# A change to a kernel

A Trainium2 kernel in Tile for eight cores. Each change is traced through the code before it is run; then its result is given, and at the end why.

## The inputs

From the reference program:

~~~python
D_MODEL = 1024
BATCH = 1
SEQ = 1024
DEPTH = 1
GRID_W = 64
CTX_LEN = 256
MIX_WIDTH = D_MODEL
POOL_WIDTH = MIX_WIDTH // 2
S5_WIDTH = MIX_WIDTH - POOL_WIDTH
POOL_WINDOWS = (2, 4, 8, 16)
N_POOL_GROUPS = len(POOL_WINDOWS)
POOL_CH = POOL_WIDTH // N_POOL_GROUPS
S5_GROUP = 16
S5_GROUPS = S5_WIDTH // S5_GROUP
S5_STATE = 64
D_FF = 2816
N_MOD = 9
EPS = 1e-6
DT_MIN = 1e-3
DT_MAX = 1e-1
kernel_name = "hybrid_pool_s5_macaron_dit_layer"
_drawn_inputs = setup_float32
def setup_float32(seed: int = 0) -> dict:
    key = jax.random.key(0)
    ks = jax.random.split(key, 24)
    f32 = jnp.float32
    D, F, G, P = D_MODEL, D_FF, S5_GROUPS, S5_STATE
    nrm = lambda k, shape, s: jax.random.normal(k, shape, f32) * s
    n_idx = jnp.arange(P, dtype=f32)
    log_dt = jax.random.uniform(ks[14], (DEPTH, 2, G), f32, math.log(DT_MIN), math.log(DT_MAX))
    return {
        "x": nrm(ks[0], (BATCH, SEQ, D), 1.0),
        "c": nrm(ks[1], (BATCH, D), 1.0),
        "ctx": nrm(ks[2], (BATCH, CTX_LEN, D), 1.0),
        "c_ctx": nrm(ks[3], (D,), 1.0),
        "norm_g": 1.0 + nrm(ks[4], (DEPTH, 3, D), 0.02),
        "w_ada": nrm(ks[5], (DEPTH, D, N_MOD * D), 0.5 * D ** -0.5),
        "b_ada": nrm(ks[6], (DEPTH, N_MOD * D), 0.01),
        "ffn_w1": nrm(ks[7], (DEPTH, 2, D, F), D ** -0.5),
        "ffn_w3": nrm(ks[8], (DEPTH, 2, D, F), D ** -0.5),
        "ffn_w2": nrm(ks[9], (DEPTH, 2, F, D), F ** -0.5),
        "w_in": nrm(ks[10], (DEPTH, D, MIX_WIDTH), D ** -0.5),
        "pool_w": nrm(ks[11], (DEPTH, N_POOL_GROUPS, POOL_CH, POOL_CH), POOL_CH ** -0.5),
        "pool_scale": 1.0 + nrm(ks[12], (DEPTH, POOL_WIDTH), 0.02),
        "s5_a_re": -0.5 + nrm(ks[13], (DEPTH, 2, G, P), 0.01),
        "s5_a_im": math.pi * n_idx + nrm(ks[15], (DEPTH, 2, G, P), 0.01),
        "s5_log_dt": log_dt,
        "s5_b_re": nrm(ks[16], (DEPTH, G, P, S5_GROUP), (2.0 * S5_GROUP) ** -0.5),
        "s5_b_im": nrm(ks[17], (DEPTH, G, P, S5_GROUP), (2.0 * S5_GROUP) ** -0.5),
        "s5_c_re": nrm(ks[18], (DEPTH, 2, G, S5_GROUP, P), (2.0 * P) ** -0.5),
        "s5_c_im": nrm(ks[19], (DEPTH, 2, G, S5_GROUP, P), (2.0 * P) ** -0.5),
        "s5_d": nrm(ks[20], (DEPTH, S5_WIDTH), 1.0),
        "s5_w_glu": nrm(ks[21], (DEPTH, S5_WIDTH, S5_WIDTH), S5_WIDTH ** -0.5),
        "w_out": nrm(ks[22], (DEPTH, MIX_WIDTH, D), MIX_WIDTH ** -0.5),
        "final_g": 1.0 + nrm(ks[23], (D,), 0.02),
    }
def setup_float32(seed=0):
    import zlib
    import numpy as np
    out = dict(_drawn_inputs(seed))
    spreads = {}
    factors = {'ctx': 64.0,
     'c_ctx': 64.0,
     'norm_g': 8.0,
     'b_ada': 5.814,
     'pool_scale': 70.92,
     's5_a_re': 64.0,
     's5_a_im': 51.872,
     's5_log_dt': 63.64,
     's5_b_re': 64.0,
     's5_b_im': 64.0,
     's5_c_re': 64.0,
     's5_c_im': 64.0,
     'final_g': 25.312,
     's5_d': 3.399,
     's5_w_glu': 4.553}
    for name, (base, spread) in spreads.items():
        noise = np.random.default_rng([zlib.crc32(name.encode()), seed]).standard_normal(out[name].shape)
        drawn = base * np.exp(spread * noise) if base else spread * noise
        out[name] = __import__('jax').numpy.asarray(drawn.astype(out[name].dtype))
    for name, factor in factors.items():
        out[name] = (out[name] * factor).astype(out[name].dtype)
    return out
def setup_inputs():
    return {k: jnp.asarray(v).astype(jnp.bfloat16) for k, v in setup_float32(0).items()}
~~~

## The kernel

This version passes the check below. Parts that the changes do not touch are left out, as marked.

~~~python
import math
import numpy as np
import ml_dtypes
from concourse import mybir
import concourse.bass as bass
from concourse.replica_groups import PhysicalAddress, get_dma_mask_from_physical, logical_to_physical_core_id
AF = mybir.ActivationFunctionType
ALU = mybir.AluOpType
AX = mybir.AxisListType
BF = mybir.dt.bfloat16
F32 = mybir.dt.float32
G = [list(range(8))]
ALL8 = ("core_a", "core_b", "hbm")
MAGIC = 12582912.0
TWO_PI = 6.283184
EPS = 1e-6
UP = [(0, 256), (256, 384), (640, 384), (1024, 384)]
DN = [(0, 2), (2, 3), (5, 3), (8, 3)]
def input_shard_spec():
    return {
        "x": (None, ALL8[:2], None),
        "ctx": (None, ALL8[:2], None),
# ... lines 23 to 37 left out
def _win(n, w):
    lo = w // 2
    hi = w - 1 - lo
    m = np.zeros((n, n))
    for t in range(n):
        a, b = max(t - lo, 0), min(t + hi + 1, n)
        m[t, a:b] = 1.0 / (b - a)
    return m
def _pool_table():
    t = np.zeros((4, 128, 192), np.float32)
    for k, w in enumerate((2, 4, 8, 16)):
        wr, wc = _win(16, w), _win(64, w)
        for p in range(128):
            for R in range(8):
                t[k, p, R * 16:R * 16 + 16] = wr[:, 2 * R + p // 64]
            t[k, p, 128:192] = wc[:, p % 64]
    return t.reshape(512, 192)
def _bc(ap, axis, n):
    ap = ap.unsqueeze(axis)
    shape = list(ap.shape)
    shape[axis] = n
    return ap.to_broadcast(shape)
def kernel(tc, ins, outs):
    nc = tc.nc
    out = outs[0]
    V, S, P, T = nc.vector, nc.scalar, nc.gpsimd, nc.tensor
    ET = mybir.EngineType
    def mask_to(src_phys, dst_phys):
        return get_dma_mask_from_physical(src_phys, dst_phys)
    def ppair(cc, out_ap, in_ap, sem):
        n = 0
        for arm in tc.SwitchCoreId([ET.Pool], n=128):
            me = arm.logical
            peer = me - me % 8 + ((me % 8) ^ 1)
            pp = logical_to_physical_core_id(peer, arm.node_id_4, trn_type="TRN2")
            pa = PhysicalAddress.from_phys(pp)
            mask = mask_to(arm.pa.phys, pp)
            n = bin(mask).count("1")
            cc.remote_dma(out_ap, in_ap, remote_sem=sem, pid=pa.pnc, routing_id=pa.rid, dma_engine_mask=mask)
        return n
    stream_no = [0]
    def stream():
        stream_no[0] += 1
        return "s%d" % stream_no[0]
    def pair_send(dst, src):
        with tc.collective(replica_groups=G, shared_outs=[dst], sems=1, stream=stream()) as cc:
            (recv,) = cc.sems
            n = ppair(cc, dst, src, recv)
            cc.wait_inc(recv, n, acquire=[dst])
    def all_gather(dst, src):
        with tc.collective(replica_groups=G, shared_outs=[dst], sems=1, stream=stream()) as cc:
            (recv,) = cc.sems
            cc.remote_dma_broadcast_einops(dst, src, remote_sem=recv, repeat="R p f -> S p R f")
            cc.wait_inc(recv, 16, acquire=[dst])
    def all_to_all(dst, src):
        with tc.collective(replica_groups=G, shared_outs=[dst], sems=1, stream=stream()) as cc:
            (recv,) = cc.sems
            cc.remote_dma_broadcast_einops(dst, src, remote_sem=recv, rearrange="R p S f -> S p R f")
            cc.wait_inc(recv, 16, acquire=[dst])
# ... lines 97 to 99 left out
    steps_d = nc.inline_tensor(np.tile(steps, (128, 1)), name="steps_c")
    with tc.sbuf_pool(name="sb", bufs=1) as sb, tc.psum_pool(name="ps", bufs=2) as ps, \
            tc.manual_schedule(engines={ET.PE, ET.Activation, ET.DVE, ET.SP}):
        def t_(shape, dt, name, tag=None):
            return sb.tile(shape, dt, name=name, tag=tag or name)
        cnt = [0]
        def p_(tag, shape=(128, 512), dt=F32):
            cnt[0] += 1
            return ps.tile(list(shape), dt, name="p%s%d" % (tag, cnt[0]), tag=tag)
        def act_set(n):
            S.preload_act_table_set(n)
        LNEXP, SILU, GELU = "natural_log_exp_and_others", "silu_and_others", "gelu_apprx_tanh_and_others"
        def rsqrt_(o, i, e=EPS, eng=V):
            eng.tensor_scalar(out=o, in0=i, scalar1=e, scalar2=None, op0=ALU.add)
            P.tensor_tensor(out=o, in0=o, in1=mhalf[:].to_broadcast(list(o.shape)), op=ALU.pow)
        def dep(a, b):
            tc.add_manual_dep(a.ins, b.ins.name, mybir.DependencyInfo(mybir.DependencyClass.Sync, mybir.DependencyReason.DATA), reason="pace")
        wq = []
        def ld(o, i, after=None, depth=2):
            d = nc.sync.dma_start(out=o, in_=i)
            if len(wq) >= depth:
                dep(d, wq[-depth])
            if after is not None:
                dep(d, after)
            wq.append(d)
        def rows(ap, o, n):
            return ap.rearrange("(k p) f -> p k f", p=128)[:, o:o + n, :]
        def cols(ap, o, n):
            return ap.rearrange("(k p) f -> p k f", p=128)[:, :, o:o + n]
        def w2_slice(w2p, m):
            for i, (o, n) in enumerate(DN[:len(w2p)]):
                if o <= m < o + n:
                    return w2p[i][:, m - o, :]
        act_set(SILU)
        ident = t_([128, 128], BF, "ident")
# ... lines 135 to 148 left out
        w2a = [t_([128, n, 1024], BF, "w2a%d" % i, "wC%d" % i) for i, (o, n) in enumerate(DN)]
        pt = [t_([128, n, 1024], BF, "pt%d" % i, "wD%d" % i) for i, (o, n) in enumerate(DN[:3])]
        D = nc.sync.dma_start
# ... lines 152 to 157 left out
        S.dma_start(out=x_own[:], in_=ins["x"][0, bass.ds(ja * 128, 128), :])
        S.dma_start(out=x_oth[:], in_=ins["x"][0, bass.ds((1 - ja) * 128, 128), :])
# ... lines 160 to 185 left out
        Yt = t_([128, 2, 2, 2, 17, 2, 16], BF, "Yt")
# ... lines 187 to 201 left out
        S.activation(out=sc[:], in_=ccol[:], func=AF.Silu)
        vt = t_([128, 114], F32, "vt")
        mod = t_([128, 72, 2], F32, "mod")
        red, parts = [], []
        def ada_part(c0, n, nm):
            pp = p_("c", (128, n, 2))
            for i in range(n):
                T.matmul(pp[:, i, :], wada[:, (c0 + i) * 128:(c0 + i + 1) * 128], sc[:], start=True, stop=True)
            part = t_([128, n * 2], F32, "part" + nm)
            parts.append(V.tensor_copy(part[:], pp[:].rearrange("p a b -> p (a b)")))
            every = t_([128, 8, n * 2], F32, "every" + nm)
            all_gather(every[:], part[:])
            def fin():
                red.append(V.tensor_reduce(out=mod[:, c0:c0 + n, :].rearrange("p a b -> p (a b)"), in_=every[:].rearrange("p r x -> p x r"), axis=AX.X, op=ALU.add))
                V.tensor_add(mod[:, c0:c0 + n, :], mod[:, c0:c0 + n, :], _bc(vt[:, c0:c0 + n], 2, 2))
            return fin
# ... lines 218 to 221 left out
        junk2 = t_([128, 1024], BF, "junk2")
        rs = t_([128, 3], F32, "rs")
        S.activation(out=junk[:], in_=x_own[:], func=AF.Square, scale=1.0 / 32, accum_out=ss[:, 0:1])
        rsqrt_(rs[:, 0:1], ss[:, 0:1], eng=P)
        V.scalar_tensor_tensor(out=junk2[:], in0=x_oth[:], scalar=1.0 / 1024, in1=x_oth[:], op0=ALU.mult, op1=ALU.mult, accum_out=ss[:, 1:2])
        rsqrt_(rs[:, 1:2], ss[:, 1:2], eng=P)
        S.activation(out=junk[0:64, :], in_=x_ctx[:], func=AF.Square, scale=1.0 / 32, accum_out=ss[0:64, 2:3])
        P.tensor_scalar(out=rs[0:64, 2:3], in0=ss[0:64, 2:3], scalar1=EPS, scalar2=None, op0=ALU.add)
        P.tensor_tensor(out=rs[0:64, 2:3], in0=rs[0:64, 2:3], in1=mhalf[0:64, :], op=ALU.pow)
        xn_own = t_([128, 1024], BF, "xn_own")
        xn_oth = t_([128, 1024], BF, "xn_oth")
        xn_ctx = t_([64, 1024], BF, "xn_ctx")
# ... lines 234 to 239 left out
        V.tensor_scalar(out=xn_own[:], in0=x_own[:], scalar1=rs[:, 0:1], scalar2=None, op0=ALU.mult)
        V.tensor_scalar(out=xn_oth[:], in0=x_oth[:], scalar1=rs[:, 1:2], scalar2=None, op0=ALU.mult)
        V.tensor_scalar(out=xn_ctx[:], in0=x_ctx[:], scalar1=rs[0:64, 2:3], scalar2=None, op0=ALU.mult)
# ... lines 243 to 270 left out
        V.scalar_tensor_tensor(out=A1[:], in0=mod[:, 8:16, :], scalar=1.0, in1=_bc(vt[:, 72:80], 2, 2), op0=ALU.add, op1=ALU.mult)
# ... lines 272 to 281 left out
        xT = t_([128, 8, 160], F32, "xT")
        BT = t_([128, 2, 2, 2, 4, 128], BF, "BT")
        Mt = t_([128, 2, 7, 128], BF, "Mt")
        rc = t_([128, 4, 80], F32, "rc")
        rsn = t_([128, 2, 4, 80], F32, "rsn")
# ... lines 287 to 290 left out
        def xs_(ri, d, q, a, n):
            return Xt[:, ri, d, q, a:a + n].rearrange("p t g c -> p (t g c)")
        def ys_(ri, d, q, a, n):
            return Yt[:, ri, d, q, a:a + n].rearrange("p t g c -> p (t g c)")
        lastp = []
        def s5_tables():
# ... lines 297 to 320 left out
            def frac(u, r):
                V.tensor_scalar(out=r, in0=u, scalar1=MAGIC, scalar2=MAGIC, op0=ALU.add, op1=ALU.subtract)
                V.tensor_sub(u, u, r)
            frac(un[:], rnd[:])
            def en_pow(n):
                V.tensor_tensor(out=en[:, :, n + 1:2 * n + 1], in0=en[:, :, 1:n + 1], in1=en[:, :, n:n + 1].to_broadcast([128, 4, n]), op=ALU.mult)
# ... lines 327 to 380 left out
            def outer(dst, dst_ri, d, pw_r, pw_i, v_r, v_i, n, op):
                e = (dst_ri + 2 * d) % 2
                t1 = t_([128, 2, 17, 16], F32, "t1_%d%d%d" % (n, d, dst_ri), ("x_own", "t1b")[e])
                t2 = t_([128, 2, 17, 16], F32, "t2_%d%d%d" % (n, d, dst_ri), ("x_oth", "t2b")[e])
                V.tensor_tensor(out=t1[:, :, 0:n, :], in0=_bc(pw_r, 3, 16), in1=_bc(v_r, 2, n), op=ALU.mult)
                V.tensor_tensor(out=t2[:, :, 0:n, :], in0=_bc(pw_i, 3, 16), in1=_bc(v_i, 2, n), op=ALU.mult)
                for g, eng in ((1, P), (0, V)):
                    h = slice(64 * g, 64 * g + 64)
                    for q in range(2):
                        i = eng.tensor_tensor(out=dst[h, dst_ri, d, q, :, g, :], in0=t1[h, q, 0:n, :], in1=t2[h, q, 0:n, :], op=op)
                        if g:
                            lastp.append(i)
# ... lines 393 to 414 left out
            for d in range(2):
# ... lines 416 to 419 left out
                yield
                outer(Yt, 1, d, yr, yi, cTi[:, d], cTn[:, d], 17, ALU.add)
                yield
        def s5_bt(d, q):
            bp = p_("c", (128, 8, 128), BF)
            for ri in range(2):
                for s in range(4):
                    T.transpose(bp[:, ri * 4 + s, :], Xt[:, ri, d, q, 4 * s:4 * s + 4].rearrange("p t g c -> p (t g c)"), ident[:])
            S.copy(BT[:, d, q].rearrange("p r s m -> p (r s) m"), bp[:])
        def s5_m(q):
            m0 = p_("d", (128, 4, 128))
            m1 = p_("d", (128, 4, 128))
            T.matmul(m0[:, 0, :], ident[:], dg[:, q, :], start=True, stop=False)
            for qq in range(4):
                for ri in range(2):
                    T.matmul(m0[32 * qq:32 * qq + 32, 0, 32 * qq:128], xs_(ri, 0, q, 15, 1), ys_(ri, 0, q, 0, 4 - qq), start=False, stop=False, tile_position=(0, 32 * qq))
                    T.matmul(m0[32 * qq:32 * qq + 32, 0, 0:32 * qq + 32], xs_(ri, 1, q, 0, 1), ys_(ri, 1, q, 16 - qq, qq + 1), start=False, stop=(ri == 1), tile_position=(0, 32 * qq))
            for d in range(1, 4):
                for ri in range(2):
# ... lines 439 to 441 left out
            V.tensor_copy(Mt[:, q, 0:4, :], m0[:])
            S.copy(Mt[:, q, 4:7, :], m1[:, 0:3, :])
        def pool_tables():
            for R in range(8):
                for h in range(2):
                    i = P.tensor_tensor(out=w2_slice(pt, R)[:, 512 * h:512 * h + 512].rearrange("p (r c) -> p r c", c=64),
                                        in0=_bc(ptab[:, R * 16 + 8 * h:R * 16 + 8 * h + 8], 2, 64), in1=_bc(ptab[:, 128:192], 1, 8), op=ALU.mult)
                    dep(i, lastp[-1])
        tabs = s5_tables()
        next(tabs)
        def up(w1p, w3p, rhs, n, act, cb=None, hold=None):
            for i, (o, wd) in enumerate(UP):
                for mm in range(wd // 128):
                    m = o // 128 + mm
                    p1 = p_("a")
                    p3 = p_("b")
                    for k in range(8):
                        T.matmul(p1[:, 0:n], w1p[i][:, k, mm * 128:(mm + 1) * 128], rhs[:, k, :], start=(k == 0), stop=(k == 7))
                    for k in range(8):
                        T.matmul(p3[:, 0:n], w3p[i][:, k, mm * 128:(mm + 1) * 128], rhs[:, k, :], start=(k == 0), stop=(k == 7))
                    sg = sb.tile([128, 320], BF, name="sg%d" % cnt[0], tag="sg%d" % (m % 2))
                    S.activation(out=sg[:, 0:n], in_=p1[:, 0:n], func=AF.Silu)
                    mi = V.tensor_mul(act[:, m, :], sg[:, 0:n], p3[:, 0:n])
                    if hold is not None:
                        hold.append(mi)
                    if cb:
                        cb(m)
        fin2 = []
        def cb(m):
            next(tabs, 1)
            if m in (6, 7):
                s5_bt(0, m - 6)
            if m in (9, 10):
                s5_bt(1, m - 9)
            if m == 9:
                fin2.append(ada_part(16, 56, "2"))
        act1 = t_([128, 11, 320], BF, "act1", "act")
        up(wA, wB, hT[:], 320, act1[:], cb)
        for _ in tabs:
            pass
        pool_tables()
        act_set(LNEXP)
        wout = [t_([128, n, 1024], BF, "wout%d" % i, "wB%d" % i) for i, (o, n) in enumerate(DN[:3])]
        wglu = t_([128, 4, 512], BF, "wglu", "wB3")
        w3b = [t_([128, 8, n], BF, "w3b%d" % i, "wA%d" % i) for i, (o, n) in enumerate(UP)]
        poolw = t_([128, 4, 128], BF, "poolw")
        fgb = t_([128, 1024], BF, "fgb")
        win = t_([128, 8, 1024], BF, "win", "wada")
        for o, n in DN[:3]:
            ld(win[:, o:o + n, :], rows(ins["w_in"][0], o, n))
        ld(poolw[:], ins["pool_w"][0].rearrange("k c d -> c k d"))
        ld(fgb[:], ins["final_g"][0:1024].partition_broadcast(128))
        for i in range(3):
            ld(wout[i][:], rows(ins["w_out"][0], *DN[i]))
        ld(wglu[:], ins["s5_w_glu"][0].rearrange("(k p) f -> p k f", p=128))
        for i in range(4):
            ld(w3b[i][:], cols(ins["ffn_w3"][0, 1], *UP[i]))
        GR = [(0, 3), (3, 3), (6, 2)]
        snd = t_([128, 8, 160], BF, "snd")
        rcv = t_([128, 8, 160], BF, "rcv", "every2")
        A2 = t_([128, 8, 2], F32, "A2")
        A3 = t_([128, 8], F32, "A3")
        g1 = t_([128, 8, 2], F32, "g1")
        g3 = t_([128, 8], F32, "g3")
        xs = t_([128, 8, 162], BF, "xs")
        xa2 = t_([128, 8, 129], BF, "xa2", "xn_oth")
        gb = t_([128, 16], BF, "gb")
        gbc = t_([128, 1024], BF, "gbc")
        g5bc = t_([128, 1024], BF, "g5bc", "xn_ctx")
        for gi, (o, n) in enumerate(GR):
            pd = p_("c", (128, 3, 160))
            for dc in range(n):
                for m in range(11):
                    T.matmul(pd[:, dc, :], w2_slice(w2a, m)[:, (o + dc) * 128:(o + dc + 1) * 128], act1[:, m, 160:320], start=(m == 0), stop=(m == 10))
            V.tensor_copy(snd[:, o:o + n, :], pd[:, 0:n, :])
            if gi == 0:
                fin2[0]()
                V.tensor_scalar(out=g1[:], in0=mod[:, 16:24, :], scalar1=0.5, scalar2=None, op0=ALU.mult)
                V.scalar_tensor_tensor(out=A2[:], in0=mod[:, 32:40, :], scalar=1.0, in1=_bc(vt[:, 80:88], 2, 2), op0=ALU.add, op1=ALU.mult)
                V.scalar_tensor_tensor(out=A3[:], in0=mod[:, 56:64, 0], scalar=1.0, in1=vt[:, 88:96], op0=ALU.add, op1=ALU.mult)
                V.tensor_scalar(out=g3[:], in0=mod[:, 64:72, 0], scalar1=0.5, scalar2=None, op0=ALU.mult)
                V.tensor_copy(xs[:, :, 160:162], mod[:, 24:32, :])
                V.tensor_copy(xa2[:, :, 128], mod[:, 48:56, 0])
                V.tensor_copy(gb[:, 0:8], mod[:, 40:48, 0])
                V.tensor_copy(gb[:, 8:16], g3[:])
            if gi == 1:
                pair_send(rcv[:, 0:6, :], snd[:, 0:6, :])
            elif gi == 2:
                pair_send(rcv[:, 6:8, :], snd[:, 6:8, :])
        for gt in range(2):
            for h in range(2):
                gp = p_("c")
                for k in range(4):
                    T.matmul(gp[:, 128 * k:128 * k + 128], gb[:, 8 * gt + 4 * h + k:8 * gt + 4 * h + k + 1].to_broadcast([128, 128]), ident[:], start=(k == 0), stop=(k == 3))
                S.copy((g5bc, gbc)[gt][:, 512 * h:512 * h + 512], gp[:])
        x1 = t_([128, 8, 160], F32, "x1", "hT")
        sq = t_([128, 8, 160], BF, "sq")
        wi = [p_("a", (128, 3, 162)), p_("a", (128, 3, 162)), p_("b", (128, 3, 162))]
        sp = p_("b", (128, 160))
        def w_in_step(k):
            for sl in range(8):
                o = wi[sl // 3]
                T.matmul(o[0:64, sl % 3, :], win[:, k, 512 + sl * 64:512 + sl * 64 + 64], xs[:, k, :], start=(k == 0 and sl % 3 == 0), stop=(k == 7 and sl in (2, 5, 7)), tile_position=(0, 0))
                T.matmul(o[64:128, sl % 3, :], win[:, k, sl * 64:sl * 64 + 64], xs[:, k, :], start=(k == 0 and sl % 3 == 0), stop=(k == 7 and sl in (2, 5, 7)), tile_position=(0, 64))
        LC = ((0, 128, 0), (128, 160, 1))
        gA = t_([128, 8, 2], F32, "gA")
        V.tensor_mul(gA[:], g1[:], A2[:])
        xA = t_([128, 2, 160], F32, "xA", "junk2")
        for k in range(8):
            for a, b, x in LC:
                V.scalar_tensor_tensor(out=xT[:, k, a:b], in0=rcv[:, k, a:b], scalar=g1[:, k, x:x + 1], in1=xT[:, k, a:b], op0=ALU.mult, op1=ALU.add)
                S.activation(out=xA[:, k % 2, a:b], in_=xT[:, k, a:b], func=AF.Copy, scale=A2[:, k, x:x + 1])
            pd = p_("cd"[k % 2], (128, 160))
            for m in range(11):
                T.matmul(pd[:], w2_slice(w2a, m)[:, k * 128:(k + 1) * 128], act1[:, m, 0:160], start=(m == 0), stop=(m == 10))
            def mk_x1():
                for a, b, x in LC:
                    V.scalar_tensor_tensor(out=x1[:, k, a:b], in0=pd[:, a:b], scalar=g1[:, k, x:x + 1], in1=xT[:, k, a:b], op0=ALU.mult, op1=ALU.add)
            if k == 7:
                mk_x1()
            for a, b, x in LC:
                V.scalar_tensor_tensor(out=xs[:, k, a:b], in0=pd[:, a:b], scalar=gA[:, k, x:x + 1], in1=xA[:, k % 2, a:b], op0=ALU.mult, op1=ALU.add)
            if k < 7:
                mk_x1()
            S.activation(out=sq[:, k, :], in_=x1[:, k, :], func=AF.Square)
            if k >= 1:
                w_in_step(k - 1)
        for k in range(8):
            T.matmul(sp[:], ones[:], sq[:, k, :], start=(k == 0), stop=(k == 7))
        w_in_step(7)
        w1b = [t_([128, 8, n], BF, "w1b%d" % i, "wC%d" % i) for i, (o, n) in enumerate(UP)]
        rbc = t_([128, 162], F32, "rbc")
        V.memset(rbc[:, 160:162], 1.0)
        S.activation(out=rbc[:, 0:160], in_=sp[:], func=AF.Ln, bias=eps[:])
        S.activation(out=rbc[:, 0:160], in_=rbc[:, 0:160], func=AF.Exp, scale=-0.5)
        act_set(GELU)
        pay = t_([128, 8, 162], BF, "pay", "snd")
        for i, (o, n) in enumerate(GR):
            V.tensor_tensor(out=pay[:, o:o + n, :], in0=wi[i][:, 0:n, :], in1=_bc(rbc[:], 1, n), op=ALU.mult)
        rx = t_([128, 8, 162], BF, "rx", "every2")
        all_to_all(rx[:], pay[:])
        s5_m(0)
        s5_m(1)
        nid = t_([128, 128], BF, "nid")
        V.tensor_scalar(out=nid[:], in0=ident[:], scalar1=-1.0, scalar2=None, op0=ALU.mult)
        idh = t_([128, 128], BF, "idh")
        V.tensor_scalar(out=idh[:], in0=ident[:], scalar1=0.5, scalar2=None, op0=ALU.mult)
        for k in range(4):
            V.tensor_mul(w2_slice(wout, k), w2_slice(wout, k), g5bc[:])
        mixb = t_([128, 3328], BF, "mixb", "act")
        u4 = mixb[:, 0:768].rearrange("p (a b) -> p a b", a=2)
        prx = mixb[:, 768:1280].rearrange("p (a b) -> p a b", a=8)
        ry_t = mixb[:, 1280:1792].rearrange("p (a b) -> p a b", a=8)
        yz = mixb[:, 1792:2816].rearrange("p (a b) -> p a b", a=8)
        st = mixb[:, 2816:3328].rearrange("p (r a b) -> p r a b", r=2, a=4)
        ub = t_([128, 2, 2], F32, "ub")
        ups = [p_("a"), p_("a")]
        for q in range(2):
            for qq in range(4):
                T.matmul(ups[q][32 * qq:32 * qq + 32, 0:320], ident[0:64, q * 32:q * 32 + 32], rx[0:64, :, qq:160:4], start=True, stop=True, tile_position=(0, 32 * qq))
            for qq in range(4):
                T.matmul(ups[q][32 * qq:32 * qq + 32, 320:322], ident[0:64, q * 32:q * 32 + 32], rx[0:64, 0, 160:162], start=True, stop=True, tile_position=(0, 32 * qq))
        ubc = [V.tensor_copy(ub[:, q, :], ups[q][:, 320:322]) for q in range(2)]
        for q in range(2):
            uv = ups[q][:, 0:320].rearrange("p (r m) -> p r m", m=40)
            if q == 0:
                V.tensor_scalar(out=u4[:, q, 64:320].rearrange("p (r m) -> p r m", m=32), in0=uv[:, :, 0:32], scalar1=ub[:, q, 0:1], scalar2=None, op0=ALU.add)
            else:
                S.activation(out=u4[:, q, 64:320].rearrange("p (r m) -> p r m", m=32), in_=uv[:, :, 0:32], func=AF.Identity, bias=ub[:, q, 0:1])
            V.tensor_scalar(out=u4[:, q, 0:64].rearrange("p (r m) -> p r m", m=8), in0=uv[:, :, 32:40], scalar1=ub[:, q, 1:2], scalar2=None, op0=ALU.add)
        for q in range(2):
            S.copy(u4[:, q, 320:384], u4[:, q, 0:64])
        for i in range(3):
            ld(w1b[i][:], cols(ins["ffn_w1"][0, 1], *UP[i]), ubc[0])
        hp_ps = p_("c", (128, 8, 64))
        for R in range(8):
            T.matmul(hp_ps[:, R, :], rx[:, R, 0:128], ident[:, 64:128], start=True, stop=True)
        hp = t_([128, 8, 64], BF, "hp", "every1")
        S.copy(hp[:], hp_ps[:])
        x1b = t_([128, 8, 128], BF, "x1b", "xT")
        S.copy(x1b[:], x1[:, :, 0:128])
        ws = [p_("bd"[d], (128, 2, 2, 80)) for d in range(2)]
        for d in range(2):
            for ri in range(2):
                for q in range(2):
                    for s in range(4):
                        rhs = u4[:, q, s:320:4] if d == 0 else u4[:, q, 380 + s:60 + s:-4]
                        T.matmul(ws[d][:, ri, q, :], BT[:, d, q, ri, s, :], rhs, start=(s == 0), stop=(s == 3))
        po = p_("c", (128, 8, 64))
        for r in range(8):
            for R in range(8):
                T.matmul(po[:, r, :], w2_slice(pt, R)[:, r * 128:(r + 1) * 128], hp[:, R, :], start=(R == 0), stop=False)
            T.matmul(po[:, r, :], nid[:], hp[:, r, :], start=False, stop=True)
        w2b = [t_([128, n, 1024], BF, "w2b%d" % i, "wD%d" % i) for i, (o, n) in enumerate(DN)]
        ppay = t_([128, 8, 64], BF, "ppay", "xs")
        S.copy(ppay[:], po[:])
        all_to_all(prx, ppay[:])
        y = [p_("a", (128, 256)), p_("a", (128, 256))]
        for q in range(2):
            ul = u4[:, q, 64:320].rearrange("p (k s) -> p k s", s=4)
            yv = y[q][:].rearrange("p (k s) -> p k s", s=4)
            T.matmul(y[q][:], Mt[:, q, 0, :], u4[:, q, 64:320], start=True, stop=False)
            for d in range(1, 4):
                T.matmul(yv[:, :, d:4], Mt[:, q, d, :], ul[:, :, 0:4 - d], start=False, stop=False)
                T.matmul(yv[:, :, 0:4 - d], Mt[:, q, 3 + d, :], ul[:, :, d:4], start=False, stop=False)
        w_ = slice(15, 79)
        for d in range(2):
            dd = slice(2 * d, 2 * d + 2)
            w = ws[d]
            pa1, pb1, g, h = [t_([128, 2, 2, 80], F32, "sc%d%d" % (i, d), tg) for i, tg in enumerate((("x_own", "x_oth", "t1b", "t2b"), ("junk2", "xn_own", "junk", "snd"))[d])]
            cf = coef[:, dd, :].rearrange("p a b -> p (a b)")
            cc_ = _bc(rc[:, dd, :], 1, 2)
            V.tensor_mul(pa1[:], w[:], cc_)
            V.tensor_mul(pb1[:], w[:, 1::-1], rsn[:, :, dd, :])
            V.tensor_add(g[:], pa1[:], pb1[:])
            for ri in range(2):
                V.tensor_tensor_scan(out=h[:, ri].rearrange("p a b -> p (a b)"), data0=cf, data1=g[:, ri].rearrange("p a b -> p (a b)"), initial=0.0, op0=ALU.mult, op1=ALU.add)
            V.tensor_mul(pa1[:, :, :, 0:64], h[:, :, :, w_], cc_[:, :, :, w_])
            V.tensor_mul(pb1[:, :, :, 0:64], h[:, 1::-1, :, w_], rsn[:, 1::-1, dd, w_])
            V.tensor_add(st[:, :, dd], pa1[:, :, :, 0:64], pb1[:, :, :, 0:64])
        for k in range(4, 8):
            V.tensor_mul(w2_slice(wout, k), w2_slice(wout, k), g5bc[:])
        yg = t_([128, 8, 2, 32], BF, "yg", "x_ctx")
        for d in range(2):
            for q in range(2):
                for s in range(4):
                    for ri in range(2):
                        lhs = ys_(ri, d, q, 4 * s + (1 if d == 0 else 0), 4)
                        rhs = st[:, ri, q, :] if d == 0 else st[:, ri, 2 + q, 63::-1]
                        T.matmul(y[q][:, s:256:4], lhs, rhs, start=False, stop=(s == 3 and d == 1 and ri == 1))
        for q in range(2):
            S.activation(out=yg[:, :, q, :], in_=y[q][:].rearrange("p (s m) -> p s m", m=32), func=AF.Gelu_apprx_tanh)
        late = t_([128, 3, 512], BF, "late", "Yt")
        ry = ry_t.rearrange("p r (a m) -> p r a m", a=2)
        all_to_all(ry_t, yg[:].rearrange("p r a m -> p r (a m)"))
        dt_ps = p_("b", (128, 4, 128), BF)
        for k in range(4):
            T.transpose(dt_ps[:, k, :], prx[:, 2 * k:2 * k + 2, :].rearrange("p a b -> p (a b)"), ident[:])
        dT, yh, th = [late[:, i].rearrange("p (j t) -> p j t", j=4) for i in (0, 1, 2)]
        V.tensor_copy(dT, dt_ps[:])
        yp_ps = p_("b", (128, 4, 128))
        for k in range(4):
            T.matmul(yp_ps[:, k, :], poolw[:, k, :], dT[:, k, :], start=True, stop=True)
        for k in range(4):
            V.tensor_scalar(out=yz[:, k, :], in0=yp_ps[:, k, :], scalar1=vt[:, 96 + k:97 + k], scalar2=None, op0=ALU.mult)
        mix = [p_("c", (128, 2, 128)), p_("d", (128, 2, 128)), p_("c", (128, 2, 128)), p_("d", (128, 2, 128))]
        def wo(k, dc):
            return w2_slice(wout, k)[:, dc * 128:(dc + 1) * 128]
        for dc in range(8):
            T.matmul(mix[dc // 2][:, dc % 2, :], ident[:], x1b[:, dc, :], start=(dc % 2 == 0), stop=False)
        for dc in range(8):
            for k in range(4):
                T.matmul(mix[dc // 2][:, dc % 2, :], wo(k, dc), yz[:, k, :], start=False, stop=False)
        yh_ps = p_("a", (128, 4, 128))
        ryv = ry.rearrange("p (j r) a m -> p r a j m", r=2)
        for qq in range(4):
            for r2 in range(2):
                for q in range(2):
                    b0 = (r2 * 2 + q) * 32
                    T.matmul(yh_ps[b0:b0 + 32, :, qq:128:4], idh[:, 32 * qq:32 * qq + 32], ryv[:, r2, q], start=True, stop=True, tile_position=(0, b0))
        V.tensor_copy(yh[:, 0:2], yh_ps[:, 0:2])
        yhc = S.copy(yh[:, 2:4], yh_ps[:, 2:4])
        ld(w1b[3][:], cols(ins["ffn_w1"][0, 1], *UP[3]), yhc)
        for i in range(2):
            ld(w2b[i][:], rows(ins["ffn_w2"][0, 1], *DN[i]))
        gl = [p_("b", (128, 2, 128)), p_("b", (128, 2, 128))]
        for j in range(4):
            for k in range(4):
                T.matmul(gl[j // 2][:, j % 2, :], wglu[:, k, j * 128:(j + 1) * 128], yh[:, k, :], start=(k == 0), stop=(k == 3))
            if j % 2:
                jj2 = slice(j - 1, j + 1)
                S.activation(out=th[:, jj2], in_=gl[j // 2][:], func=AF.Tanh)
                V.scalar_tensor_tensor(out=yz[:, 4 + j - 1:4 + j + 1, :], in0=th[:, jj2], scalar=1.0, in1=yh[:, jj2], op0=ALU.add, op1=ALU.mult)
        act_set(LNEXP)
        x2b = t_([128, 8, 128], BF, "x2b", "xn_own")
        for dc in range(8):
            for k in range(4, 8):
                T.matmul(mix[dc // 2][:, dc % 2, :], wo(k, dc), yz[:, k, :], start=False, stop=(k == 7 and dc % 2 == 1))
            if dc % 2:
                for k in (dc - 1, dc):
                    V.tensor_scalar(out=xa2[:, k, 0:128], in0=mix[k // 2][:, k % 2, :], scalar1=A3[:, k:k + 1], scalar2=None, op0=ALU.mult)
                S.activation(out=sq[:, dc - 1:dc + 1, 0:128], in_=mix[dc // 2][:], func=AF.Square)
        for i in range(4):
            V.tensor_copy(x2b[:, 2 * i:2 * i + 2, :], mix[i][:])
        rb2 = t_([128, 129], F32, "rb2")
        rbo = t_([128, 129], F32, "rbo")
        V.memset(rb2[:, 128:129], 1.0)
        xa2o = t_([128, 8, 129], BF, "xa2o", "xn_ctx")
        def rstd2():
            sp2 = p_("a", (128, 128))
            for k in range(8):
                T.matmul(sp2[:], ones[:], sq[:, k, 0:128], start=(k == 0), stop=(k == 7))
            S.activation(out=rb2[:, 0:128], in_=sp2[:], func=AF.Ln, bias=eps[:])
            S.activation(out=rb2[:, 0:128], in_=rb2[:, 0:128], func=AF.Exp, scale=-0.5)
            act_set(SILU)
            with tc.collective(replica_groups=G, shared_outs=[xa2o[:], rbo[:]], sems=2, stream=stream()) as cc:
                sa, sbm = cc.sems
                n = ppair(cc, xa2o[:], xa2[:], sa)
                cc.wait_inc(sa, n, acquire=[xa2o[:]])
                n = ppair(cc, rbo[:], rb2[:], sbm)
                cc.wait_inc(sbm, n, acquire=[rbo[:]])
        fin = t_([128, 2, 7, 512], BF, "fin", "wada")
        act2 = t_([128, 2, 11, 128], BF, "act2", "act")
        xb = t_([128, 2048], F32, "xb", "BT")
        xtail = t_([128, 2, 512], F32, "xtail", "Xt")
        for i in range(5):
            P.tensor_mul(w2_slice(w2b, i), w2_slice(w2b, i), gbc[:])
        hold = []
        def up2(rhs, rb, act, mid=None, cb=None):
            for i, (o, wd) in enumerate(UP):
                for mm in range(wd // 128):
                    m = o // 128 + mm
                    p1 = p_("a")
                    p3 = p_("b")
                    for k in range(8):
                        T.matmul(p1[:, 0:129], w1b[i][:, k, mm * 128:(mm + 1) * 128], rhs[:, k, :], start=(k == 0), stop=(k == 7))
                    if m == 0 and mid:
                        mid()
                    for k in range(8):
                        T.matmul(p3[:, 0:129], w3b[i][:, k, mm * 128:(mm + 1) * 128], rhs[:, k, :], start=(k == 0), stop=(k == 7))
                    sg = sb.tile([128, 320], BF, name="sg%d" % cnt[0], tag="sg%d" % (m % 2))
                    at = xb[:, 258 * (m % 2):258 * (m % 2) + 129]
                    ut = xb[:, 258 * (m % 2) + 129:258 * (m % 2) + 258]
                    V.tensor_mul(at, p1[:, 0:129], rb)
                    S.activation(out=sg[:, 0:128], in_=at[:, 0:128], func=AF.Silu, bias=at[:, 128:129])
                    V.tensor_mul(ut, p3[:, 0:129], rb)
                    hold.append(V.scalar_tensor_tensor(out=act[:, m, :], in0=ut[:, 0:128], scalar=ut[:, 128:129], in1=sg[:, 0:128], op0=ALU.add, op1=ALU.mult))
                    if cb:
                        cb(m)
        def cb3(m):
            if m == 0:
                for i in range(2, 4):
                    ld(w2b[i][:], rows(ins["ffn_w2"][0, 1], *DN[i]), hold[11])
                for i in (9, 10):
                    P.tensor_mul(w2_slice(w2b, i), w2_slice(w2b, i), gbc[:])
            if m == 1:
                P.memset(fin[:], 0.0)
            if m in (5, 6, 7, 8):
                V.tensor_mul(w2_slice(w2b, m), w2_slice(w2b, m), gbc[:])
        up2(xa2[:], rb2[:], act2[:, 0], rstd2)
        up2(xa2o[:], rbo[:], act2[:, 1], None, cb3)
        act_set(LNEXP)
        snd2 = t_([128, 1024], BF, "snd2", "x_oth")
        rcv2 = t_([128, 1024], BF, "rcv2", "x_ctx")
        for h in range(2):
            pd = p_("c")
            for m in range(11):
                T.matmul(pd[:], act2[:, 1, m, :], w2_slice(w2b, m)[:, 512 * h:512 * h + 512], start=(m == 0), stop=(m == 10))
            if h:
                S.copy(snd2[:, 512:1024], pd[:])
            else:
                V.tensor_copy(snd2[:, 0:512], pd[:])
        pair_send(rcv2[:], snd2[:])
        s3 = t_([128, 2], F32, "s3")
        e3 = t_([128, 1], F32, "e3")
        jk2 = xb[:, 1024:2048]
        for h in range(2):
            hs = slice(512 * h, 512 * h + 512)
            pd = p_("d")
            for m in range(11):
                T.matmul(pd[:], act2[:, 0, m, :], w2_slice(w2b, m)[:, hs], start=(m == 0), stop=False)
            for k in range(4):
                T.matmul(pd[:, 128 * k:128 * k + 128], x2b[:, 4 * h + k, :], ident[:], start=False, stop=False)
            T.matmul(pd[:], ident[:], rcv2[:, hs], start=False, stop=True)
            S.activation(out=jk2[:, hs], in_=pd[:], func=AF.Square, scale=1.0 / 32, accum_out=s3[:, h:h + 1])
            V.tensor_mul(xtail[:, h], pd[:], fgb[:, hs])
            if h == 0:
                V.tensor_scalar(out=e3[:], in0=s3[:, 0:1], scalar1=EPS, scalar2=None, op0=ALU.add)
        ms = t_([128, 1], F32, "ms")
        S.activation(out=ms[:], in_=s3[:, 1:2], func=AF.Ln, bias=e3[:])
        S.activation(out=ms[:], in_=ms[:], func=AF.Exp, scale=-0.5)
        o_t = t_([128, 1024], BF, "o_t", "x_own")
        V.tensor_scalar(out=o_t[:, 0:512], in0=xtail[:, 0], scalar1=ms[:, 0:1], scalar2=None, op0=ALU.mult)
        S.activation(out=o_t[:, 512:1024], in_=xtail[:, 1], func=AF.Copy, scale=ms[:, 0:1])
        with tc.collective(replica_groups=G, shared_outs=[fin[:]], sems=2, stream=stream()) as cc:
            sems = cc.sems
# ... lines 818 to 842 left out
~~~

## The check

Each version is built for the chip and then run in the instruction-level simulator with its race detector on. The run must end, and the outputs must be finite and agree with the reference within bounds. A version can fail by a data race, a semaphore race, a deadlock, NaN or inf, wrong values, a read of memory that it has not written, or a refusal by the build. The simulator fills memory that was never written with NaN and refuses most reads of bytes that still belong to an earlier tile. Tile gives a tile its slot at its first write; tiles of one tag take their slots in the order in which the code first writes them, while other ready work may be reordered; a deadlock over slots is found when the kernel is built.

## Change 1, to the kernel above

~~~diff
--- before.py
+++ after.py
@@ -473,7 +473,7 @@
                 s5_bt(0, m - 6)
             if m in (9, 10):
                 s5_bt(1, m - 9)
-            if m == 9:
+            if m == 8:
                 fin2.append(ada_part(16, 56, "2"))
         act1 = t_([128, 11, 320], BF, "act1", "act")
         up(wA, wB, hT[:], 320, act1[:], cb)
@@ -489,16 +489,9 @@
         win = t_([128, 8, 1024], BF, "win", "wada")
         for o, n in DN[:3]:
             ld(win[:, o:o + n, :], rows(ins["w_in"][0], o, n))
-        ld(poolw[:], ins["pool_w"][0].rearrange("k c d -> c k d"))
-        ld(fgb[:], ins["final_g"][0:1024].partition_broadcast(128))
-        for i in range(3):
-            ld(wout[i][:], rows(ins["w_out"][0], *DN[i]))
-        ld(wglu[:], ins["s5_w_glu"][0].rearrange("(k p) f -> p k f", p=128))
-        for i in range(4):
-            ld(w3b[i][:], cols(ins["ffn_w3"][0, 1], *UP[i]))
         GR = [(0, 3), (3, 3), (6, 2)]
         snd = t_([128, 8, 160], BF, "snd")
-        rcv = t_([128, 8, 160], BF, "rcv", "every2")
+        rcv = t_([128, 8, 160], BF, "rcv")
         A2 = t_([128, 8, 2], F32, "A2")
         A3 = t_([128, 8], F32, "A3")
         g1 = t_([128, 8, 2], F32, "g1")
@@ -513,7 +506,7 @@
             for dc in range(n):
                 for m in range(11):
                     T.matmul(pd[:, dc, :], w2_slice(w2a, m)[:, (o + dc) * 128:(o + dc + 1) * 128], act1[:, m, 160:320], start=(m == 0), stop=(m == 10))
-            V.tensor_copy(snd[:, o:o + n, :], pd[:, 0:n, :])
+            S.copy(snd[:, o:o + n, :], pd[:, 0:n, :])
             if gi == 0:
                 fin2[0]()
                 V.tensor_scalar(out=g1[:], in0=mod[:, 16:24, :], scalar1=0.5, scalar2=None, op0=ALU.mult)
@@ -524,10 +517,10 @@
                 V.tensor_copy(xa2[:, :, 128], mod[:, 48:56, 0])
                 V.tensor_copy(gb[:, 0:8], mod[:, 40:48, 0])
                 V.tensor_copy(gb[:, 8:16], g3[:])
-            if gi == 1:
-                pair_send(rcv[:, 0:6, :], snd[:, 0:6, :])
+            if gi == 0:
+                pair_send(rcv[:, 0:3, :], snd[:, 0:3, :])
             elif gi == 2:
-                pair_send(rcv[:, 6:8, :], snd[:, 6:8, :])
+                pair_send(rcv[:, 3:8, :], snd[:, 3:8, :])
         for gt in range(2):
             for h in range(2):
                 gp = p_("c")
@@ -544,26 +537,29 @@
                 T.matmul(o[0:64, sl % 3, :], win[:, k, 512 + sl * 64:512 + sl * 64 + 64], xs[:, k, :], start=(k == 0 and sl % 3 == 0), stop=(k == 7 and sl in (2, 5, 7)), tile_position=(0, 0))
                 T.matmul(o[64:128, sl % 3, :], win[:, k, sl * 64:sl * 64 + 64], xs[:, k, :], start=(k == 0 and sl % 3 == 0), stop=(k == 7 and sl in (2, 5, 7)), tile_position=(0, 64))
         LC = ((0, 128, 0), (128, 160, 1))
-        gA = t_([128, 8, 2], F32, "gA")
-        V.tensor_mul(gA[:], g1[:], A2[:])
-        xA = t_([128, 2, 160], F32, "xA", "junk2")
+        def late_loads(i0):
+            ld(poolw[:], ins["pool_w"][0].rearrange("k c d -> c k d"), i0)
+            ld(fgb[:], ins["final_g"][0:1024].partition_broadcast(128))
+            for i in range(3):
+                ld(wout[i][:], rows(ins["w_out"][0], *DN[i]))
+            ld(wglu[:], ins["s5_w_glu"][0].rearrange("(k p) f -> p k f", p=128))
+            for i in range(4):
+                ld(w3b[i][:], cols(ins["ffn_w3"][0, 1], *UP[i]))
         for k in range(8):
-            for a, b, x in LC:
-                V.scalar_tensor_tensor(out=xT[:, k, a:b], in0=rcv[:, k, a:b], scalar=g1[:, k, x:x + 1], in1=xT[:, k, a:b], op0=ALU.mult, op1=ALU.add)
-                S.activation(out=xA[:, k % 2, a:b], in_=xT[:, k, a:b], func=AF.Copy, scale=A2[:, k, x:x + 1])
             pd = p_("cd"[k % 2], (128, 160))
             for m in range(11):
-                T.matmul(pd[:], w2_slice(w2a, m)[:, k * 128:(k + 1) * 128], act1[:, m, 0:160], start=(m == 0), stop=(m == 10))
-            def mk_x1():
-                for a, b, x in LC:
-                    V.scalar_tensor_tensor(out=x1[:, k, a:b], in0=pd[:, a:b], scalar=g1[:, k, x:x + 1], in1=xT[:, k, a:b], op0=ALU.mult, op1=ALU.add)
-            if k == 7:
-                mk_x1()
+                T.matmul(pd[:], w2_slice(w2a, m)[:, k * 128:(k + 1) * 128], act1[:, m, 0:160], start=(m == 0), stop=False)
+            T.matmul(pd[:], ident[:], rcv[:, k, :], start=False, stop=True)
             for a, b, x in LC:
-                V.scalar_tensor_tensor(out=xs[:, k, a:b], in0=pd[:, a:b], scalar=gA[:, k, x:x + 1], in1=xA[:, k % 2, a:b], op0=ALU.mult, op1=ALU.add)
-            if k < 7:
-                mk_x1()
+                i = V.scalar_tensor_tensor(out=x1[:, k, a:b], in0=pd[:, a:b], scalar=g1[:, k, x:x + 1], in1=xT[:, k, a:b], op0=ALU.mult, op1=ALU.add)
+            for a, b, x in LC:
+                S.activation(out=xs[:, k, a:b], in_=x1[:, k, a:b], func=AF.Copy, scale=A2[:, k, x:x + 1])
             S.activation(out=sq[:, k, :], in_=x1[:, k, :], func=AF.Square)
+            if k == 0:
+                late_loads(i)
+            if k in (4, 5, 6):
+                for r in (2 * k - 8, 2 * k - 7):
+                    V.tensor_mul(w2_slice(wout, r), w2_slice(wout, r), g5bc[:])
             if k >= 1:
                 w_in_step(k - 1)
         for k in range(8):
@@ -586,8 +582,6 @@
         V.tensor_scalar(out=nid[:], in0=ident[:], scalar1=-1.0, scalar2=None, op0=ALU.mult)
         idh = t_([128, 128], BF, "idh")
         V.tensor_scalar(out=idh[:], in0=ident[:], scalar1=0.5, scalar2=None, op0=ALU.mult)
-        for k in range(4):
-            V.tensor_mul(w2_slice(wout, k), w2_slice(wout, k), g5bc[:])
         mixb = t_([128, 3328], BF, "mixb", "act")
         u4 = mixb[:, 0:768].rearrange("p (a b) -> p a b", a=2)
         prx = mixb[:, 768:1280].rearrange("p (a b) -> p a b", a=8)
@@ -598,7 +592,7 @@
         ups = [p_("a"), p_("a")]
         for q in range(2):
             for qq in range(4):
-                T.matmul(ups[q][32 * qq:32 * qq + 32, 0:320], ident[0:64, q * 32:q * 32 + 32], rx[0:64, :, qq:160:4], start=True, stop=True, tile_position=(0, 32 * qq))
+                upm = T.matmul(ups[q][32 * qq:32 * qq + 32, 0:320], ident[0:64, q * 32:q * 32 + 32], rx[0:64, :, qq:160:4], start=True, stop=True, tile_position=(0, 32 * qq))
             for qq in range(4):
                 T.matmul(ups[q][32 * qq:32 * qq + 32, 320:322], ident[0:64, q * 32:q * 32 + 32], rx[0:64, 0, 160:162], start=True, stop=True, tile_position=(0, 32 * qq))
         ubc = [V.tensor_copy(ub[:, q, :], ups[q][:, 320:322]) for q in range(2)]
@@ -612,7 +606,7 @@
         for q in range(2):
             S.copy(u4[:, q, 320:384], u4[:, q, 0:64])
         for i in range(3):
-            ld(w1b[i][:], cols(ins["ffn_w1"][0, 1], *UP[i]), ubc[0])
+            ld(w1b[i][:], cols(ins["ffn_w1"][0, 1], *UP[i]), upm)
         hp_ps = p_("c", (128, 8, 64))
         for R in range(8):
             T.matmul(hp_ps[:, R, :], rx[:, R, 0:128], ident[:, 64:128], start=True, stop=True)
@@ -651,56 +645,63 @@
             pa1, pb1, g, h = [t_([128, 2, 2, 80], F32, "sc%d%d" % (i, d), tg) for i, tg in enumerate((("x_own", "x_oth", "t1b", "t2b"), ("junk2", "xn_own", "junk", "snd"))[d])]
             cf = coef[:, dd, :].rearrange("p a b -> p (a b)")
             cc_ = _bc(rc[:, dd, :], 1, 2)
-            V.tensor_mul(pa1[:], w[:], cc_)
-            V.tensor_mul(pb1[:], w[:, 1::-1], rsn[:, :, dd, :])
-            V.tensor_add(g[:], pa1[:], pb1[:])
+            R_ = (V, P)[d]
+            if d:
+                w = t_([128, 2, 2, 80], F32, "wsb", "rcv")
+                S.copy(w[:], ws[d][:])
+            R_.tensor_mul(pa1[:], w[:], cc_)
+            R_.tensor_mul(pb1[:], w[:, 1::-1], rsn[:, :, dd, :])
+            R_.tensor_add(g[:], pa1[:], pb1[:])
             for ri in range(2):
                 V.tensor_tensor_scan(out=h[:, ri].rearrange("p a b -> p (a b)"), data0=cf, data1=g[:, ri].rearrange("p a b -> p (a b)"), initial=0.0, op0=ALU.mult, op1=ALU.add)
             V.tensor_mul(pa1[:, :, :, 0:64], h[:, :, :, w_], cc_[:, :, :, w_])
             V.tensor_mul(pb1[:, :, :, 0:64], h[:, 1::-1, :, w_], rsn[:, 1::-1, dd, w_])
             V.tensor_add(st[:, :, dd], pa1[:, :, :, 0:64], pb1[:, :, :, 0:64])
-        for k in range(4, 8):
-            V.tensor_mul(w2_slice(wout, k), w2_slice(wout, k), g5bc[:])
         yg = t_([128, 8, 2, 32], BF, "yg", "x_ctx")
-        for d in range(2):
+        late = t_([128, 3, 512], BF, "late", "BT")
+        dT, yh, th = [late[:, i].rearrange("p (j t) -> p j t", j=4) for i in (0, 1, 2)]
+        def readout(d):
             for q in range(2):
                 for s in range(4):
                     for ri in range(2):
                         lhs = ys_(ri, d, q, 4 * s + (1 if d == 0 else 0), 4)
                         rhs = st[:, ri, q, :] if d == 0 else st[:, ri, 2 + q, 63::-1]
                         T.matmul(y[q][:, s:256:4], lhs, rhs, start=False, stop=(s == 3 and d == 1 and ri == 1))
-        for q in range(2):
-            S.activation(out=yg[:, :, q, :], in_=y[q][:].rearrange("p (s m) -> p s m", m=32), func=AF.Gelu_apprx_tanh)
-        late = t_([128, 3, 512], BF, "late", "Yt")
-        ry = ry_t.rearrange("p r (a m) -> p r a m", a=2)
-        all_to_all(ry_t, yg[:].rearrange("p r a m -> p r (a m)"))
-        dt_ps = p_("b", (128, 4, 128), BF)
-        for k in range(4):
-            T.transpose(dt_ps[:, k, :], prx[:, 2 * k:2 * k + 2, :].rearrange("p a b -> p (a b)"), ident[:])
-        dT, yh, th = [late[:, i].rearrange("p (j t) -> p j t", j=4) for i in (0, 1, 2)]
-        V.tensor_copy(dT, dt_ps[:])
-        yp_ps = p_("b", (128, 4, 128))
-        for k in range(4):
-            T.matmul(yp_ps[:, k, :], poolw[:, k, :], dT[:, k, :], start=True, stop=True)
-        for k in range(4):
-            V.tensor_scalar(out=yz[:, k, :], in0=yp_ps[:, k, :], scalar1=vt[:, 96 + k:97 + k], scalar2=None, op0=ALU.mult)
+        readout(0)
         mix = [p_("c", (128, 2, 128)), p_("d", (128, 2, 128)), p_("c", (128, 2, 128)), p_("d", (128, 2, 128))]
         def wo(k, dc):
             return w2_slice(wout, k)[:, dc * 128:(dc + 1) * 128]
         for dc in range(8):
             T.matmul(mix[dc // 2][:, dc % 2, :], ident[:], x1b[:, dc, :], start=(dc % 2 == 0), stop=False)
+        dt_ps = p_("b", (128, 4, 128), BF)
+        for k in range(4):
+            T.transpose(dt_ps[:, k, :], prx[:, 2 * k:2 * k + 2, :].rearrange("p a b -> p (a b)"), ident[:])
+        S.copy(dT, dt_ps[:])
+        yp_ps = p_("b", (128, 4, 128))
+        for k in range(4):
+            T.matmul(yp_ps[:, k, :], poolw[:, k, :], dT[:, k, :], start=True, stop=True)
+        readout(1)
+        for q in range(2):
+            S.activation(out=yg[:, :, q, :], in_=y[q][:].rearrange("p (s m) -> p s m", m=32), func=AF.Gelu_apprx_tanh)
+        ry = ry_t.rearrange("p r (a m) -> p r a m", a=2)
+        all_to_all(ry_t, yg[:].rearrange("p r a m -> p r (a m)"))
+        for k in range(4):
+            V.tensor_scalar(out=yz[:, k, :], in0=yp_ps[:, k, :], scalar1=vt[:, 96 + k:97 + k], scalar2=None, op0=ALU.mult)
+        for k in (6, 7):
+            V.tensor_mul(w2_slice(wout, k), w2_slice(wout, k), g5bc[:])
         for dc in range(8):
             for k in range(4):
                 T.matmul(mix[dc // 2][:, dc % 2, :], wo(k, dc), yz[:, k, :], start=False, stop=False)
-        yh_ps = p_("a", (128, 4, 128))
+        yh_ps = [p_("a", (128, 2, 128)), p_("a", (128, 2, 128))]
         ryv = ry.rearrange("p (j r) a m -> p r a j m", r=2)
-        for qq in range(4):
-            for r2 in range(2):
-                for q in range(2):
-                    b0 = (r2 * 2 + q) * 32
-                    T.matmul(yh_ps[b0:b0 + 32, :, qq:128:4], idh[:, 32 * qq:32 * qq + 32], ryv[:, r2, q], start=True, stop=True, tile_position=(0, b0))
-        V.tensor_copy(yh[:, 0:2], yh_ps[:, 0:2])
-        yhc = S.copy(yh[:, 2:4], yh_ps[:, 2:4])
+        for jh in range(2):
+            for qq in range(4):
+                for r2 in range(2):
+                    for q in range(2):
+                        b0 = (r2 * 2 + q) * 32
+                        T.matmul(yh_ps[jh][b0:b0 + 32, :, qq:128:4], idh[:, 32 * qq:32 * qq + 32], ryv[:, r2, q, 2 * jh:2 * jh + 2], start=True, stop=True, tile_position=(0, b0))
+        V.tensor_copy(yh[:, 0:2], yh_ps[0][:])
+        yhc = S.copy(yh[:, 2:4], yh_ps[1][:])
         ld(w1b[3][:], cols(ins["ffn_w1"][0, 1], *UP[3]), yhc)
         for i in range(2):
             ld(w2b[i][:], rows(ins["ffn_w2"][0, 1], *DN[i]))
@@ -712,10 +713,13 @@
                 jj2 = slice(j - 1, j + 1)
                 S.activation(out=th[:, jj2], in_=gl[j // 2][:], func=AF.Tanh)
                 V.scalar_tensor_tensor(out=yz[:, 4 + j - 1:4 + j + 1, :], in0=th[:, jj2], scalar=1.0, in1=yh[:, jj2], op0=ALU.add, op1=ALU.mult)
+        for dc in range(8):
+            for k in (4, 5):
+                T.matmul(mix[dc // 2][:, dc % 2, :], wo(k, dc), yz[:, k, :], start=False, stop=False)
         act_set(LNEXP)
         x2b = t_([128, 8, 128], BF, "x2b", "xn_own")
         for dc in range(8):
-            for k in range(4, 8):
+            for k in (6, 7):
                 T.matmul(mix[dc // 2][:, dc % 2, :], wo(k, dc), yz[:, k, :], start=False, stop=(k == 7 and dc % 2 == 1))
             if dc % 2:
                 for k in (dc - 1, dc):
@@ -770,15 +774,17 @@
                         cb(m)
         def cb3(m):
             if m == 0:
-                for i in range(2, 4):
-                    ld(w2b[i][:], rows(ins["ffn_w2"][0, 1], *DN[i]), hold[11])
                 for i in (9, 10):
                     P.tensor_mul(w2_slice(w2b, i), w2_slice(w2b, i), gbc[:])
             if m == 1:
                 P.memset(fin[:], 0.0)
-            if m in (5, 6, 7, 8):
-                V.tensor_mul(w2_slice(w2b, m), w2_slice(w2b, m), gbc[:])
-        up2(xa2[:], rb2[:], act2[:, 0], rstd2)
+            if m in (2, 3, 4, 5):
+                V.tensor_mul(w2_slice(w2b, m + 3), w2_slice(w2b, m + 3), gbc[:])
+        def cb2(m):
+            if m == 1:
+                for i in range(2, 4):
+                    ld(w2b[i][:], rows(ins["ffn_w2"][0, 1], *DN[i]), hold[0])
+        up2(xa2[:], rb2[:], act2[:, 0], rstd2, cb2)
         up2(xa2o[:], rbo[:], act2[:, 1], None, cb3)
         act_set(LNEXP)
         snd2 = t_([128, 1024], BF, "snd2", "x_oth")
~~~

### Trace

1. Hunks in order.
- `ada_part(16, 56, "2")` moves from m==9 to m==8 (PSUM tag c, every2).
- The ten loads poolw, fgb, wout, wglu, w3b move into `late_loads`; `rcv` gets its own tag.
- The snd copies go from V to S.
- The pair sends become 0:3 at gi 0 and 3:8 at gi 2.
- In the k loop, rcv is added on PE through `ident`; `xs` is made on S from x1; gA and xA go; wout rows 0..5 are scaled here.
- The old scaling of rows 0..3 goes; w1b loads wait on `upm` instead of `ubc[0]`.
- Scan set d=1: S copies ws[1] to `wsb` (tag rcv), and Pool does three ops.
- `late` moves to tag BT; readout is split; mix, dt_ps and yp_ps move forward; yh_ps becomes two a tiles; the k=4..7 matmuls split.
- w2b[2..3] loads move to cb2; V scales rows 5..8 at m=2..5.

2. ada_part. Does the earlier place upset tag c? The c order was bt(0,0), cT_ps, bt(0,1), bt(1,0), ada, bt(1,1). It is now bt(0,0), cT_ps, bt(0,1), ada, bt(1,0), bt(1,1). With two slots, ada takes cT_ps's, which is emptied by a V copy issued at m=7. bt(1,0) at m=9 takes bt(0,1)'s, emptied at m=7. `fin2[0]()` still runs at gi 0, after the append.

3. rcv coverage. Which columns are sent before they are written? gi 0 has (o,n)=(0,3), so `S.copy(snd[:, 0:3, :])` precedes the send of 0:3. gi 1 writes 3:6, gi 2 writes 6:8, then 3:8 is sent. Together all of 0:8 is received. The tag every2 now holds every2 (read by the reduce inside fin2), then rx, whose first write comes after. pd is fp32 PSUM and snd is bf16 SBUF, which is legal for ScalarE.

4. k loop values. Old: xT' = xT + g1·rcv, x1 = pd·g1 + xT', xs = pd·g1·A2 + A2·xT' = A2·x1. New: pd' = pd + rcv (eleven matmuls with stop False, then `T.matmul(pd[:], ident[:], rcv[:, k, :], start=False, stop=True)`), x1 = pd'·g1 + xT, xs = A2·x1. These are equal up to rounding. Only m=0 has start=True, and pd has its own bank, so nothing clears the partial sum.
Shapes: rcv[:, k, :] is [128,160], bf16 in SBUF, a legal moving operand.
Columns 160:162 of xs still come from V at gi 0. sq[k] reads the full x1[k]. w_in_step(k-1) runs for k=1..7 and w_in_step(7) after the loop, so all eight xs rows are used after S writes them.

5. Is there a cycle through the pair send? At k=0 PE waits for rcv[0]. The sends need the snd copies and the readiness of all eight cores of `G`, which precede this in code on every core. PE work standing later feeds neither send.

6. late_loads. At k=0 `i` is the second x1 instruction (columns 128:160), already issued on V. The first `ld` takes it as a dependency; the others follow in SP order with the depth-2 chain. V at k=4 first reads wout rows 0 and 1, loaded behind a V instruction of k=0, so the dependency runs forward. The wB and wA slots are freed by `up`, which ended before. g5bc is written by the S copies before the loop. Rows: k=4 gives 0,1; k=5 gives 2,3; k=6 gives 4,5; later 6,7. Each row is scaled exactly once, and poolw, wglu, w3b and fgb are read only later.

7. upm. The name is left at q=1, qq=3, a PE matmul that precedes the loads. Does the new pacing endanger w1b? Its slots wC hold w2a, whose last reader is the k=7 pd group, earlier on PE; the slot release orders the write. The dependency only paces.

8. The d=1 branch. Pool may not read PSUM (the Trainium skill, on PSUM, says GpSimd has no port there). `S.copy(w[:], ws[d][:])` first moves it into wsb, 2·2·80·4 = 1280 bytes in a 2560-byte slot. rcv's last reader is the k=7 ident matmul, earlier than the ws matmuls. All Pool operands, pa1 (junk2), pb1 (xn_own), g (junk), rc and rsn, are SBUF. The reversed read `w[:, 1::-1]` selects indices 1 and 0, as on V. The three free dims are unchanged. The scan on V reads g under Tile's tracking. Pool ops read only their own partitions, so the skew between Q7 cores moves no data across them.

9. PSUM slots after ws. Tag d: the fifth tile since s5_m is ws[1]; mix[1] takes a slot that s5_m(1) left after its copies; mix[3] takes ws[1]'s, freed by the wsb copy. S order is hp, x1b, ppay, wsb, dT, gelu, and wsb depends only on ws matmuls that precede mix on PE.
Tag c: hp_ps and po are emptied by S.copy(hp) and S.copy(ppay).
Tag b: dt_ps takes wi[2]'s slot. yp_ps takes ws[0]'s, freed by V's d=0 multiplies, which do not wait for PE's later work.
Tag a: the two yh_ps tiles need both y tiles, freed by the gelu copies; ry depends on those too. No cycle over slots appears.

10. PE waits. readout(0) needs st 0:2 from V. dt_ps needs prx, whose sender ppay is copied by S before wsb. yp waits on dT, copied by S ahead of gelu. gelu stands behind readout(1), which stands behind yp. S does not meet gelu before dT, so the chain closes forward. Pool may sit in prx's wait before the d=1 ops, but every core's ppay comes before those ops.

11. Accumulation. y[q] is started once on Mt; readout(0) ends with stop False; the final stop is at d=1. Other tiles written in between occupy other banks. mix starts at even dc and clears its own bank; odd dc finds clear bits and overwrites. k 0..3, then 4,5, then 6,7 are added, each once. xa2 reads mix after k=7 of an odd dc.

12. late on BT. BT is 8192 bytes, late 3072. BT's last readers are the ws matmuls; the dT write follows. xb shares the tag and is first written in up2, after yh and th are last read. The order BT, late, xb matches the first-write order. xa2o shares xn_ctx with g5bc, whose last read is rows 6,7 on V, before rstd2.

13. yh_ps. For each jh, `ryv[:, r2, q, 2 * jh:2 * jh + 2]` is [128,2,32] and the output `[b0:b0+32, :, qq:128:4]` is [32,2,32]. Four quadrants by four qq fill 128×2×128. Nothing accumulates across these groups, so repeated start=True loses no value. V and S now read different banks.

14. cb2. At m=1 hold has two entries, so hold[0] exists. The w2b[2..3] slots' pt reads ended with po. These loads now precede cb3's Pool scaling of rows 9,10 and V scaling of m+3 = 5,6,7,8; with Pool on 0..4 every row 0..10 is scaled once, before the final matmuls.

15. Space. rcv adds a slot of 2560 bytes; gA returns 64. The total cannot be formed with tiles left out. input_shard_spec, late_small, s5_m and s5_tables are partly left out; nothing printed makes them decide.

16. Weighing. No fault was found. The riskiest new access is Pool's arithmetic on the d=1 scan input, closed by `S.copy(w[:], ws[d][:])`; next are the early mix tiles, closed by that same copy freeing ws[1]. What remains is the SBUF total and an unseen tag holder. The forecast is that the version should pass.

Verdict before the run: it passes the check (chance of passing: 82 in 100).

### Result

The version passed the check.

## Why change 1 passed

A near version deadlocked:

~~~text
concourse.bass_interp.DeadlockException: Deadlock detected!
Tile xa2o_2066 (needed by I-2099, InstRemoteDMABroadcastHostgenTriggerAnt from kernel.py::741) is waiting for a slot of tag 'xn_ctx' of pool 'sb' (bufs=1); all of that tag's slots are held by g5bc_860.
Tile late_1851 (needed by I-1885, InstTensorCopy from kernel.py::679) is waiting for a slot of tag 'Yt' of pool 'sb' (bufs=1); all of that tag's slots are held by Yt_152.
If the tiles on a line above must be live at the same time, raise bufs= for their tag or give some of them another tag.
[cut]
~~~

From that version to this one:

~~~diff
--- before.py
+++ after.py
@@ -659,5 +659,5 @@
             V.tensor_add(st[:, :, dd], pa1[:, :, :, 0:64], pb1[:, :, :, 0:64])
         yg = t_([128, 8, 2, 32], BF, "yg", "x_ctx")
-        late = t_([128, 3, 512], BF, "late", "Yt")
+        late = t_([128, 3, 512], BF, "late", "BT")
         dT, yh, th = [late[:, i].rearrange("p (j t) -> p j t", j=4) for i in (0, 1, 2)]
         def readout(d):
~~~

The place where the change could most easily have broken is `late`. Its first write, `S.copy(dT, dt_ps[:])`, now comes before `readout(1)`. On PE the `yp_ps` matmuls, which read `dT`, also precede `readout(1)`, which reads `Yt` through `ys_`.

The near version differs in one line: it gives `late` the tag `"Yt"`. The `dT` write then needs the slot of `Yt`, which is freed only after `readout(1)`. That readout is behind the `yp_ps` matmuls on PE, and those need `dT`. This is the message's `late_1851` line, with the slot held by `Yt_152`. The `xa2o_2066` line is likely a consequence: `g5bc_860` is still to be read by V for rows 6 and 7, after V's `yz` operations on `yp_ps`.

The passing version uses `"BT"`. The last printed readers of `BT` are the `ws` matmuls, earlier on PE than the transposes, so the slot frees without needing `dT`. The rule comes from the message and the code: a one-slot tag must not pass to a tile whose first write is needed by work that precedes the old tile's last reader on the same in-order queue.

In the kernel before the change, tag `Yt` was safe because both readout passes stood before the `dT` copy.

The trace in hindsight. The forecast was right. Step 12 decided it ("BT's last readers are the ws matmuls; the dT write follows"), together with step 10's order on PE; neither says why the old tag `Yt` would now deadlock, and step 16 ranks other accesses as riskiest.

Step 10's "Pool may sit in prx's wait" is false: `cc.wait_inc` by default executes nothing and holds no engine; this core's later reads and writes of `prx` wait for the count.

Step 14's "The w2b[2..3] slots' pt reads" is false for slot 3: `pt` is built over `DN[:3]`, so it has no tile on `wD3`; an earlier holder there is not printed.

The pass settles step 16's doubts about the SBUF total and an unseen tag holder for the build. Behaviour on a chip was not run.

To carry over. When work is moved ahead of part of a loop that was split, check for each one-slot tag that the old tile's last reader does not now stand, on an in-order queue, behind work that needs the new tile's first write.
